# A change to a kernel

A Trainium2 kernel in raw Bass. Each change is traced through the code before it is run; then its result is given, and at the end why.

## The inputs

From the reference program:

~~~python
D_MODEL = 2048
BATCH = 1
SEQ = 512
DEPTH = 1
D_M = D_MODEL
N_M_HEADS = 8
M_V_DIM = D_M // N_M_HEADS
M_QK_DIM = M_V_DIM // 2
D_QK = N_M_HEADS * M_QK_DIM
D_G = D_MODEL
N_G_HEADS = 8
G_DIM = D_G // N_G_HEADS
D_MIX = D_M + D_G
CHUNK = 128
CONV_W = 4
EPS = 1e-6
COL_SIZES = (D_QK, D_QK, D_M, D_M, D_M, N_M_HEADS, N_M_HEADS, D_G, D_G, D_G)
D_IN = sum(COL_SIZES)
_first_inputs = first_inputs
_narrow_inputs = first_inputs
DEPTH_2 = 2
N_META = 16
D_MIX_2 = D_MODEL
CONV_W_2 = D_MIX_2 // 4
CONV_K = 31
HEAD_DIM = 64
N_HEADS = (D_MIX_2 // 2) // HEAD_DIM
N_KV = 4
GROUP = N_HEADS // N_KV
ATT_W = N_HEADS * HEAD_DIM
KV_W = N_KV * HEAD_DIM
WINDOW = 128
BLOCK = 128
ROT_DIM = HEAD_DIM // 4
ROPE_THETA = 500000.0
LRU_W = D_MIX_2 // 4
LRU_HEADS = 8
LRU_HEAD_DIM = LRU_W // LRU_HEADS
LRU_CONV_K = 4
LRU_C = 8.0
IN_WIDTHS = (CONV_W_2, CONV_W_2, CONV_W_2,
             ATT_W, KV_W, KV_W, ATT_W,
             LRU_W, LRU_W)
IN_TOTAL = sum(IN_WIDTHS)
LN_EPS = 1e-5
def setup_inputs(seed=0):
    out = dict(first_inputs(seed))
    for name, value in second_inputs(seed + 1).items():
        if name != "x":
            out[name + "_2"] = value
    return out
def setup_inputs(seed=0):
    import zlib
    import numpy as np
    out = dict(_drawn_inputs(seed))
    spreads = {}
    factors = {'ln_in_g_2': 2.855,
     'conv_dw_b_2': 8.0,
     'conv_ln_g_2': 52.567,
     'conv_ln_b_2': 53.044,
     'conv_pw_b_2': 38.531,
     'attn_sinks_2': 47.819,
     'lru_conv_b_2': 7.919,
     'lru_ba_2': 196.26,
     'lru_bx_2': 64.0,
     'ln_in_b_2': 3.76}
    for name, (base, spread) in spreads.items():
        noise = np.random.default_rng([zlib.crc32(name.encode()), seed]).standard_normal(out[name].shape)
        drawn = base * np.exp(spread * noise) if base else spread * noise
        out[name] = __import__('jax').numpy.asarray(drawn.astype(out[name].dtype))
    for name, factor in factors.items():
        out[name] = (out[name] * factor).astype(out[name].dtype)
    return out
~~~

## The kernel

This version passes the check below. Parts that the changes do not touch are left out, as marked.

~~~python
from contextlib import ExitStack
import numpy as np
import concourse.bass as bass
from concourse import mybir
F32 = mybir.dt.float32
F32R = mybir.dt.float32r
ACT = mybir.ActivationFunctionType
ALU = mybir.AluOpType
AX = mybir.AxisListType
ds = bass.ds
P = 128
D = 2048
KT = D // P
S = 512
ST = S // P
H = 8
# ... lines 17 to 26 left out
L = NM + S
# ... lines 28 to 51 left out
U_OUT_G = U_SGU + 3 * PLAIN
PLAIN_G = 2
U_OUT_M = U_OUT_G + PLAIN_G
U_LAYER = U_OUT_M + 9
# ... lines 56 to 75 left out
O_K, O_V, O_K2, O_GRP, O_CG, O_PW, O_OUT = 0, 1, 2, 3, 19, 21, 22
H0 = NM + S // 2
COLS = (slice(0, H0), slice(H0, L))
REAL = slice(NM, L)
REAL_COLS = (slice(NM, H0), slice(H0, L))
TOKS = (slice(0, S // 2), slice(S // 2, S))
# ... lines 82 to 101 left out
def program(nc, a, out):
# ... lines 103 to 115 left out
    with ExitStack() as ctx:
        base = (nc.sbuf_base + 31) // 32 * 32
        limit = nc.sbuf_top
# ... lines 119 to 121 left out
            def take(self, name, shape, dt=F32):
                size = 4
                for n in shape[1:]:
                    size *= n
                t = nc.alloc_sbuf_tensor_at(name, shape, dt, offset=self.at)
                self.at += (size + 31) // 32 * 32
                assert self.at <= limit, (name, self.at - limit)
                return t
        r0 = Region(base)
        ps = ctx.enter_context(nc.psum_tensor("ps", [P, 8, 512], F32))
# ... lines 132 to 149 left out
        at = r0.take("a_t", [P, ST, H])
# ... lines 151 to 159 left out
        acc = nc.alloc_sbuf_tensor_at("acc", [P, KT, S], F32, offset=ym_at)
# ... lines 161 to 213 left out
        zz_at = rc.at
        zz = rc.take("z_silu_m", [P, 2, S])
        vf = nc.alloc_sbuf_tensor_at("v_feature_major", [P, 2, S], F32, offset=zz_at)
        bc = rc.take("gate_bc", [P, 2, S])
        pj_at = rc.at
        pj = rc.take("p_tiles", [P, 5 * 256])
        sq = nc.alloc_sbuf_tensor_at("square", [P, 2, S], F32, offset=pj_at)
# ... lines 221 to 224 left out
        tmp = ro.take("out_tmp", [P, 2, S])
        r2 = Region(big)
        res = r2.take("residual", [P, KT, L])
        y2_at = r2.at
        y2 = r2.take("y_layer", [P, KT, L])
        work2 = r2.at
# ... lines 231 to 233 left out
        v2_at = rr.at
        v2 = rr.take("v_tokens", [P, 3, L])
        hole = v2_at + NKV * HD * 4
        mo = nc.alloc_sbuf_tensor_at("meta_out", [P, NM], F32, offset=hole)
        vm = nc.alloc_sbuf_tensor_at("v_meta_pair", [P, P], F32, offset=hole + NM * 4)
        rot = nc.alloc_sbuf_tensor_at("rotation", [P, P], F32, offset=hole + (NM + P) * 4)
# ... lines 240 to 242 left out
        shape_at = rr.at
# ... lines 244 to 248 left out
        assert rr.at <= y2_at, rr.at - y2_at
        chi = nc.alloc_sbuf_tensor_at("c_high", [P, CT, L], F32R, offset=big)
        clo = nc.alloc_sbuf_tensor_at("c_low", [P, CT, L], F32R, offset=big + CT * L * 4)
        cgt = nc.alloc_sbuf_tensor_at("c_gate_silu", [P, CT, L], F32, offset=big + 2 * CT * L * 4)
# ... lines 253 to 261 left out
        wa = nc.alloc_sbuf_tensor_at("w_a_diag", [P, P], F32, offset=tri_at)
        wx = rw.take("w_x_diag", [P, P])
        ma0 = rw.take("first_mask", [P, NM + BLK])
        assert L * 4 <= PW * 4 and 3 * L * 4 <= 2 * PW * 4
        rcv = nc.alloc_sbuf_tensor_at("r_conv", [P, L], F32, offset=work2)
        rga = nc.alloc_sbuf_tensor_at("r_gate_a", [P, L], F32, offset=work2 + L * 4)
        rth = nc.alloc_sbuf_tensor_at("r_tanh", [P, L], F32, offset=work2 + 2 * L * 4)
        rgs = t1
        rn = Region(ro.at)
        S3G = big + 77888
        wt_g = nc.alloc_sbuf_tensor_at("w_sum_out", [P, KH, P], F32, offset=S3G + 2 * BLOCK)
        pq_g = nc.alloc_sbuf_tensor_at("product_copy_out", [P, SH], F32, offset=S3G + 2 * BLOCK + KH * P * 4)
        u2_g = nc.alloc_sbuf_tensor_at("partial_copy_out", [P, SH], F32, offset=S3G + 2 * BLOCK + KH * P * 4 + SH * 4)
        assert S3G + 2 * BLOCK + KH * P * 4 + 2 * SH * 4 <= limit
        sf_g = {n: nc.alloc_sbuf_tensor_at(f"out_sum{n}", [P, KH, SH], F32, offset=o)
                for n, o in ((B_S3, S3G + BLOCK), (B_S2, ym_at + 2 * BLOCK), (B_S1, ym_at + 3 * BLOCK), (B_S4, rn.at))}
        sblk_g = dict(sblk)
        sblk_g[B_S3] = (nc.alloc_sbuf_tensor_at("out_s3_high", [P, KH, SH], F32R, offset=S3G),
                        nc.alloc_sbuf_tensor_at("out_s3_low", [P, KH, SH], F32R, offset=S3G + BLOCK))
        mnat = nc.alloc_sbuf_tensor_at("meta_natural", [NM, D], F32, offset=rn.at)
        lrb = rn.take("norm_scale_bc", [P, L])
        tmp2 = rn.take("out_tmp_layer", [P, 2, L])
        mub = rn.take("norm_mean_bc", [P, L])
        dif = rn.take("norm_difference", [P, L])
        dsq = rn.take("norm_square", [P, L])
        dsum = rn.take("norm_sum", [P, L])
        dsqs = rn.take("norm_square_sum", [P, L])
# ... lines 289 to 294 stand in the diff
        rn.at = (rn.at + 31) // 32 * 32
        pst = rn.take("out_stats", [P, ST, 8, 6])
        pmv = rn.take("out_mean_var", [P, ST, 2])
        prs = rn.take("out_deviation", [P, ST, 1])
        wh2 = nc.alloc_sbuf_tensor_at("w_high_last", [P, 4, 4, 256], F32R, offset=big)
        wl2 = nc.alloc_sbuf_tensor_at("w_low_last", [P, 4, 4, 256], F32R, offset=big + 4 * 4 * 256 * 4)
        assert 2 * 4 * 4 * 256 * 4 <= KT * L * 4
        htok = nc.alloc_sbuf_tensor_at("h_tokens", [P, ST, D], F32, offset=y2_at)
# ... lines 303 to 309 left out
        evac = sem("evac")
# ... lines 311 to 337 left out
        acc_in, tmp_used, meta_in, meta_tr, meta_ok = (
            sem("acc_in"), sem("tmp_used"), sem("meta_in"), sem("meta_tr"), sem("meta_ok"))
# ... lines 340 to 366 left out
        span = lambda n: COLS if n < LAYERS else REAL_COLS
# ... lines 368 to 385 left out
        def _(sp):
            passed_blocks = 0
            def load(U, src, pair=None, wide=256):
                for j in range(4):
                    sp.wait_ge(lo_ready, 4 * U + passed_blocks - 3 + j)
                    for i in range(2):
                        if pair:
                            sp.dma_start(raw[:, j, :, i * P:(i + 1) * P], pair[i](j, slice(0, 4))).then_inc(raw_full[j], 16)
                        else:
                            sp.dma_start(raw[:, j, 2 * i:2 * i + 2, 0:wide], src(j, slice(2 * i, 2 * i + 2))).then_inc(raw_full[j], 16)
# ... lines 396 to 399 left out
            for j in range(4):
                for i, c in enumerate((C_I, C_F)):
                    sp.dma_start(raw[:, j, :, i * GW:(i + 1) * GW], cols(w_in, c, GW)(j, slice(0, 4))).then_inc(raw_full[j], 16)
# ... lines 403 to 424 left out
            for j in range(4):
                sp.wait_ge(lo_ready, done(S_END - 1, B_S4 if j == 3 else B_S3))
                for i in range(2):
                    sp.dma_start(raw[:, j, 2 * i:2 * i + 2, :], cols(w_out, 0, row=KT)(j, slice(2 * i, 2 * i + 2))).then_inc(raw_full[j], 16)
# ... lines 429 to 437 left out
            for j in range(4):
                sp.wait_ge(lo_ready, done(S_GEND - 1, B_S4 if j == 3 else B_S3))
                for i in range(2):
                    sp.dma_start(raw[:, j, 2 * i:2 * i + 2, :], cols(w_out, 0)(j, slice(2 * i, 2 * i + 2))).then_inc(raw_full[j], 16)
# ... lines 442 to 477 left out
        def _(pool):
# ... lines 479 to 511 left out
            def gates(h):
                pool.wait_ge(den_max, h)
                pool.dma_start(bc[:], gate_rows[ds(h, 1)].squeeze(0).partition_broadcast(P)).then_inc(bc_in, 16)
# ... lines 515 to 523 left out
            for j in range(2):
                pool.dma_start(acc[:, 4 * j:4 * j + 4, :], x_t[:, 4 * j:4 * j + 4, :]).then_inc(acc_in, 16)
# ... lines 526 to 528 left out
            pool.dma_start(acc[:, 8:16, :], x_t[:, 8:16, :]).then_inc(acc_in, 16)
            pool.wait_ge(s_low, 16)
            pool.dma_start(mnat[:], a["meta_tokens_2"]).then_inc(meta_in, 16)
            def parameters(l):
                row = 0
                for name, n in (("conv_dw_w_2", TAPS * CT), ("conv_dw_b_2", CT), ("conv_ln_g_2", CT), ("conv_ln_b_2", CT),
# ... lines 535 to 539 left out
                    pool.dma_start(prow2[row % P:row % P + n, row // P, :], v[ds(l, 1)].squeeze(0)).then_inc(pl_in, 16)
# ... lines 541 to 544 left out
            for l in range(LAYERS):
# ... lines 546 to 552 left out
                pool.dma_start(small[:, 0:NH], a["attn_sinks_2"][ds(l, 1)].squeeze(0).partition_broadcast(P)).then_inc(sink_in, 16)
                with pool.Fori(0, NKV) as g:
# ... lines 555 to 589 left out
                    pool.wait_ge(evac, 2 * (U_LAYER + N_LAYER * l + O_GRP + 4 * g + 1) + 2)
# ... lines 591 to 606 left out
        def _(pe):
            passed_blocks = 0
            def three(dst, k, w, tok, m, j, kt, first, last):
                wc = slice(m * P, (m + 1) * P)
                pe.matmul(dst, wh[:, j, kt, wc], xh[:, k, tok], start=first, stop=False)
                pe.matmul(dst, wh[:, j, kt, wc], xl[:, k, tok], start=False, stop=False)
                return pe.matmul(dst, wl[:, j, kt, wc], xh[:, k, tok], start=False, stop=last)
            def three_t(dst, k, tok, j, kt, first, last):
                pe.matmul(dst, xh[:, k, tok], wh[:, j, kt, :], start=first, stop=False)
                pe.matmul(dst, xl[:, k, tok], wh[:, j, kt, :], start=False, stop=False)
                return pe.matmul(dst, xh[:, k, tok], wl[:, j, kt, :], start=False, stop=last)
            def begin(U, m):
                if not (isinstance(U, int) and U == 0):
                    pe.wait_ge(evac, 2 * U + m - 1)
# ... lines 621 to 625 left out
            def arrive(U, m, j, fill, k=None):
                if m == 0:
                    pe.wait_ge(lo_ready, 4 * U + passed_blocks + j + 1)
                    pe.wait_ge(x_ready, fill + 4 * (j + 1))
            def unit(U, fill, wide=False, after=(None, None), mid=(None, None), hook=None, tok=slice(0, S), real=(False, False)):
                for m in range(2):
                    begin(U, m)
                    for j in range(4):
                        arrive(U, m, j, fill)
                        for kt in range(4):
# ... lines 636 to 638 left out
                            elif wide:
                                for q in range(2):
                                    last = three(ps[:, 2 * m + q, 0:LH], k, None, slice(q * LH, (q + 1) * LH), m, j, kt, k == 0, k == KT - 1)
                            else:
                                last = three(ps[:, m, :], k, None, tok, m, j, kt, k == 0, k == KT - 1)
                        end_piece(U, m, j, last)
                        if j == 1 and mid[m]:
                            mid[m]()
                        if hook:
# ... lines 648 to 654 stand in the diff
                        for j in range(4):
                            if i == 0:
                                arrive(U, m, j, fill)
                                if m == 1 and later:
                                    pe.wait_ge(x_ready, fill + later + 4 * (j + 1))
                            for kt in range(4):
                                k = 4 * j + kt
# ... lines 662 to 667 stand in the diff
            pe.wait_ge(ident_in, 16)
            for i in range(ST):
                pe.wait_ge(part_in[i], 16)
                for g in range(4):
                    if i and g == 0:
                        pe.wait_ge(tr_act_free, i)
                    elif i:
# ... lines 675 to 701 left out
            for j in range(4):
                pe.wait_ge(lo_ready, j + 1)
                for kt in range(4):
                    k = 4 * j + kt
                    pe.wait_ge(x_ready, k + 1)
                    for w, x in ((wh, xh), (wh, xl), (wl, xh)):
                        last = pe.matmul(ps[0:2 * GW, 0, :], w[:, j, kt, 0:2 * GW], x[:, k, 0:S], start=(k == 0 and w is wh and x is xh),
                                         stop=(k == KT - 1 and w is wl))
                        if k == 0 and w is wl:
# ... lines 711 to 719 left out
            def mix(h, row_bank, bank):
# ... lines 721 to 725 left out
                for c in range(2):
                    for n in range(ST):
                        last = pe.matmul(ps[:, bank + c, n * P:(n + 1) * P], vn[:, n, c * P:(c + 1) * P],
                                         wst[:, ds(h, 1), :], start=True, stop=True)
                last.then_inc(sgu_done, 1)
            def unit_blocks(s, banks, slots, hook=None):
                a_, c_, b_ = banks
                dst = {B_A11: a_, B_A12: c_, B_S2: a_, B_S1: b_, B_S3: a_, B_S4: b_, B_A22: a_}
                for i in range(7):
# ... lines 735 to 741 left out
                    if i == B_S1:
                        pe.wait_ge(c21, s + 1)
                        pe.wait_ge(evac, 2 * U_OUT_G)
# ... lines 745 to 775 left out
            pe.wait_ge(evac, 2 * U_OUT_G - 1)
# ... lines 777 to 793 left out
            with pe.Fori(0, H) as h:
# ... lines 795 to 826 left out
                for u, hook in enumerate((None, scores, values, squares)):
                    unit_blocks(s + u, banks_mlstm(u), [(7 * u + i) % 4 for i in range(7)], hook)
# ... lines 829 to 842 left out
            def norm_mean(n, q):
                c = span(n)[q]
                pe.wait_ge(ln_local, 2 * n + q + 1)
                pe.matmul(ps[:, 4 + q, 0:c.stop - c.start], ones[:], dif[:, c], start=True, stop=True).then_inc(ln_mean, 1)
# ... lines 847 to 850 left out
            def product(U, m, bank, tok, fill=None, end=None, hook=None):
                dst = ps[:, bank, 0:tok.stop - tok.start]
                for j in range(4):
                    if fill is not None:
                        arrive(U, m, j, fill)
                    for kt in range(4):
                        k = 4 * j + kt
                        last = three(dst, k, None, tok, m, j, kt, k == 0, k == KT - 1)
                    if end:
# ... lines 860 to 866 stand in the diff
                        free(m)
                    product(U, m, banks[m], tok, fill, lambda j, last: end_piece(U, m, j, last), hook)
            def finish(n, U, fill, toks):
                unit_half(U, fill, toks[0], (0, 2))
                for m in range(2):
                    begin(U + 1, m)
                    def end(j, last):
                        if j == 3:
                            last.then_inc(half_done, 1)
                    product(U + 1, m, 1 + 2 * m, toks[0], fill, end)
                def stats(i):
                    if i == 3:
                        norm_mean(n, 0)
                    if i == 5:
                        norm_var(n, 0)
                for m in range(2):
                    product(U + 1, m, 2 * m, toks[1], None, lambda j, last: end_piece(U + 1, m, j, last), stats)
                unit_half(U + 2, fill, toks[1], (1, 3), lambda m: pe.wait_ge(half_evac, 2 * n + m + 1))
            with pe.Fori(0, 6) as d:
                unit(U_OUT_M + d, 2 * KT, tok=slice(NM, L))
            finish(0, U_OUT_M + 6, 2 * KT, (slice(NM, H0), COLS[1]))
            def sum_features(src, n, bank, parts):
                for d in range(n):
                    for q, c in enumerate(parts):
                        last = pe.matmul(ps[:, bank + q, 0:c.stop - c.start], ones[:], src(d)[:, c],
                                         start=(d == 0), stop=(d == n - 1))
                return last
            for l in range(LAYERS):
                U = U_LAYER + N_LAYER * l
                fill0 = (3 + 3 * l) * KT
# ... lines 897 to 911 stand in the diff
                        pe.transpose(ps[:, 4, 0:P], prow2[:, 0, :], ident[:])
                        pe.transpose(ps[:, 5, 0:ROWS_L2], prow2[0:ROWS_L2, 1, :], ident[0:ROWS_L2, 0:ROWS_L2]).then_inc(pl_tr, 1)
                unit_half(U + O_K2, fill, COLS[1], (1, 2), hook=parameters)
                def rotate_k():
                    pe.wait_ge(evac, 2 * (U + O_K2) + 2)
                    pe.wait_ge(shape_in, 48 * (l + 1))
                    pe.wait_ge(pl_ok, l + 1)
# ... lines 919 to 922 left out
                unit(U + O_GRP, fill, wide=True, hook=lambda n: rotate_k() if n == 1 else None, real=(real, real))
                def group(g, ending=None):
# ... lines 925 to 927 left out
                    def rotate(t):
                        if t == 0:
                            pe.wait_ge(evac, 2 * V + 2)
# ... lines 931 to 935 left out
                        for q, c in enumerate(parts):
                            last = pe.matmul(ps[:, 4 + 2 * t + q, 0:c.stop - c.start], rot[:], qrw[:, t, c], start=True, stop=True)
                        last.then_inc(rot_mm, 1)
                    def score(i, n):
                        q = qrw[:, i // 2, :]
                        bank = 4 + n % 2
# ... lines 942 to 947 left out
                        last = pe.matmul(ps[:, bank, 0:w], q[:, tq:tq + BLK], kz[:, i % 2, max(n - 1, 0), 0:w],
                                         start=True, stop=True)
                        if n == 0 and not real:
                            last = pe.matmul(ps[:, bank, 160:160 + NM], q[:, 0:BLK], kz[:, i % 2, 0, 0:NM],
# ... lines 952 to 969 left out
                    def meta_queries(c):
                        y = y2[:, ds(Y_ATT + 2 * g + c, 1), S:S + NM].squeeze(1)
                        return pe.matmul(ps[:, 6, 3 * BLK + 2 * NM:3 * BLK + 3 * NM], vm[:], y, start=True, stop=True)
                    def value_pair(c):
# ... lines 974 to 985 left out
                        y = y2[:, ds(Y_ATT + 2 * g + c, 1), 0:S].squeeze(1)
# ... lines 987 to 1005 left out
                    def behind(first):
                        def hook(n):
                            n += first
                            if n == 8:
                                rotate(0)
                                rotate(1)
                            elif n >= 11:
                                step(n - 11)
# ... lines 1014 to 1043 left out
                for t in range(CT):
                    if t < 2:
                        pe.wait_ge(evac, 2 * (U + O_PW) - 1 + t)
# ... lines 1047 to 1070 left out
            for n in range(6):
                W = U + O_OUT + n
                for m in range(2):
                    begin(W, m)
                    for j in range(4):
                        arrive(W, m, j, fill + KT)
                        for i in range(2):
                            tok = NM + (2 * m + i) * P
# ... lines 1079 to 1088 left out
                    if m == 0:
                        if n == 0:
                            pe.wait_ge(evac, 2 * (U + O_PW) + 2)
# ... lines 1092 to 1095 left out
            for e, i in ((0, 0), (0, 1), (1, 0), (1, 1), (0, 2), (1, 2), (0, 3), (1, 3)):
                w_hi, w_lo = ((wh, wl), (wh2, wl2))[e]
                tok = slice(NM + i * P, NM + (i + 1) * P)
# ... lines 1099 to 1112 left out
        def _(act):
            passed_blocks = landed_blocks = 0
            def high(U, j):
                act.wait_ge(raw_full[j], 32 * U + landed_blocks + 32)
                if not (isinstance(U, int) and U == 0):
                    act.wait_ge(piece_used, 4 * U + passed_blocks - 3 + j)
                act.activation(wh[:, j], raw[:, j], ACT.Copy).then_inc(hi_ready, 1)
# ... lines 1120 to 1124 left out
            def take(U, m, dst, src, fn=ACT.Copy, **kw):
                passed(U, m)
                act.activation(dst, src, fn, **kw).then_inc(evac, 1)
# ... lines 1128 to 1130 left out
            def gate_high(j):
                act.wait_ge(raw_full[j], 32)
                act.activation(wh[:, j, :, 0:2 * GW], raw[:, j, :, 0:2 * GW], ACT.Copy).then_inc(hi_ready, 1)
# ... lines 1134 to 1154 left out
            act.activation(par[:, 1, 0:ROWS1], ps[:, 1, 0:ROWS1], ACT.Copy).then_inc(par_ok, 1)
# ... lines 1156 to 1164 left out
            act.activation(li[:], ps[0:H, 0, :], ACT.Identity, bias=small[0:H, 60:61]).then_inc(evac, 2)
# ... lines 1166 to 1173 left out
            def high_block(s, i, slot, free):
# ... lines 1175 to 1182 left out
                act.wait_ge(piece_used, free)
                act.activation(whb[:, slot], weight(s, i), ACT.Copy).then_inc(hi_ready, 1)
            def keep_p1(s, banks):
                act.wait_ge(piece_used, done(s, B_A11))
                act.wait_ge(c22, s + 1)
                act.activation(pq_at(s)[:], ps[:, banks[0], 0:SH], ACT.Copy).then_inc(pq_ok, 1)
            def keep_u2(s, banks):
                act.wait_ge(piece_used, done(s, B_S2))
                act.wait_ge(c12, s + 1)
                act.activation(u2_at(s)[:], ps[:, banks[0], 0:SH], ACT.Copy).then_inc(u2_ok, 1)
            def keep_q5(s, banks):
                act.wait_ge(piece_used, done(s, B_S1))
                act.wait_ge(c11, s + 2)
                act.activation(pq_at(s)[:], ps[:, banks[2], 0:SH], ACT.Copy).then_inc(pq_ok, 1)
# ... lines 1197 to 1205 left out
            def split_high(n, src, blocks=sblk):
                for q in range(2):
                    k = slice(4 * q, 4 * q + 4)
                    act.activation(blocks[n][0][:, k, :], src[:, k, :], ACT.Copy).then_inc(s_high, 1)
            act.sem_inc(c21, 1)
            for h in range(PLAIN):
# ... lines 1212 to 1247 left out
                if h == 0:
# ... lines 1249 to 1253 left out
                    act.activation(at[:].rearrange("p i h -> p (i h)"), ps[:, 7, 0:ST * H], ACT.Copy).then_inc(at_ok, 1)
# ... lines 1255 to 1281 left out
            def fill_piece(j, src, to):
                for k in (4 * j, 4 * j + 2):
                    act.activation(xh[:, k:k + 2, to], src[:, k:k + 2, :], ACT.Copy).then_inc(xh_done, 2)
# ... lines 1285 to 1364 left out
            for d in range(PLAIN_G):
                U = U_OUT_G + d
                for m in range(2):
                    act.wait_ge(tmp_used, 2 * d + m + 1)
                    take(U, m, tmp[:, m, :], ps[:, m, :])
# ... lines 1370 to 1382 left out
            for e in range(8 - PLAIN_G):
# ... lines 1384 to 1391 left out
                if s + 1 < S_GEND:
                    high_block(s + 1, B_A11, SLOT_G[B_A11], done(s, B_S3))
                    high_block(s + 1, B_A12, SLOT_G[B_A12], done(s, B_S4))
                    act.wait_ge(tmp_used, 2 + 2 * PLAIN_G + 2 * e)
                    corner(s, banks, tmp[:, 0, SH:S])
# ... lines 1397 to 1400 left out
                for j in range(3):
                    high(U_OUT_M, j)
                act.wait_ge(piece_used, done(s, B_S4))
                for j in range(2):
                    act.wait_ge(part_in[j], 48)
                    fill_piece(j, yst, slice(NM, L))
                high(U_OUT_M, 3)
                act.wait_ge(piece_used, done(s, B_A22))
                act.wait_ge(tmp_used, 2 + 2 * PLAIN_G + 2 * e)
                corner(s, banks, tmp[:, 0, SH:S])
                for j in range(2, 4):
                    act.wait_ge(part_in[j], 48)
                    fill_piece(j, yst, slice(NM, L))
# ... lines 1414 to 1416 left out
            act.activation(res[:, :, 0:NM], ps[:, 5, 0:KT * NM].rearrange("p (d n) -> p d n", n=NM), ACT.Copy)\
               .then_inc(meta_ok, 1)
            with act.Fori(0, 6) as d:
                for m in range(2):
                    act.wait_ge(tmp_used, 16 + 2 * d + m + 1)
                    take(U_OUT_M + d, m, tmp[:, m, :], ps[:, m, :])
                    if m == 0:
                        for j in range(4):
                            high(U_OUT_M + d + 1, j)
            def norm_mean(n, q):
                act.wait_ge(ln_mean, 2 * n + q + 1)
                c = span(n)[q]
                act.activation(mub[:, c], ps[:, 4 + q, 0:c.stop - c.start], ACT.Copy, scale=1.0 / P).then_inc(mu_ok, 1)
            def norm_root(n, q):
                act.wait_ge(ln_mm, 2 * n + q + 1)
                c = span(n)[q]
                act.activation(lrb[:, c], ps[:, 6 + q, 0:c.stop - c.start], ACT.Sqrt, scale=1.0 / D,
                               bias=small[:, 59:60]).then_inc(ln_rt, 1)
            def norm_tile(n, q, d, split):
                act.wait_ge(ln_t, 2 * KT * n + KT * q + d + 1)
                c = span(n)[q]
                r = res[:, d, c]
                act.activation(y2[:, d, c], r, ACT.Identity, bias=plc(PL_PB + d), scale=plc(PL_PG + d)).then_inc(y_full, 1)
# ... lines 1440 to 1454 stand in the diff
                    act.wait_ge(half_done, 2 * n + m + 1)
                    act.activation(t[:, m, 0:w[0]], ps[:, 1 + 2 * m, 0:w[0]], ACT.Copy).then_inc(half_evac, 1)
                act.activation(small[:, 58:59], small[:, 63:64], ACT.Sqrt)
                norm_mean(n, 0)
                part(4, U + 1)
                high(U + 2, 0)
                norm_root(n, 0)
# ... lines 1462 to 1477 stand in the diff
                real = l + 1 == LAYERS
# ... lines 1479 to 1493 stand in the diff
                act.activation(v2[:, 0:2, 0:256], ps[:, 1, :].rearrange("p (b n) -> p b n", b=2), ACT.Copy)
                take(U + O_V, 0, v2[:, 2, 0:256], ps[:, 3, 0:256])
                act.drain()
                act.dma_start(x_res[:, :, COLS[1]], y2[:, :, COLS[1]]).then_inc(res_out, 16)
                for j in range(4):
                    high(U + O_K2, j)
                take(U + O_V, 1, v2[:, 1:3, H0:L], ps[:, 0, :].rearrange("p (b n) -> p b n", b=2))
                take(U + O_K2, 0, krw[:, 0, COLS[1]], ps[:, 1, 0:L - H0])
                for j in range(4):
                    high(U + O_GRP, j)
                take(U + O_K2, 1, krw[:, 1, COLS[1]], ps[:, 2, 0:L - H0])
                act.wait_ge(pl_tr, l + 1)
                act.activation(pl[:, 0, :], ps[:, 4, 0:P], ACT.Copy)
                act.activation(pl[:, 1, 0:ROWS_L2], ps[:, 5, 0:ROWS_L2], ACT.Copy).then_inc(pl_ok, 1)
# ... lines 1508 to 1516 left out
                def group(gp, s):
# ... lines 1518 to 1521 left out
                    def keys(h):
                        k = krw[s * HD:(s + 1) * HD, ds(gp, 1), :].squeeze(1)
                        z = kz[h * HD:(h + 1) * HD, h]
                        for e in range(3):
                            act.activation(z[:, e, NM:], k[:, NM + e * BLK:NM + (e + 2) * BLK], ACT.Copy)
                        for e in range(3):
                            last = act.activation(z[:, e, 0:NM], k[:, 0:NM], ACT.Copy)
                        return last
                    def values():
                        act.wait_ge(pv_done, A)
                        for q in range(2):
                            act.activation(vz[:, 2 * q:2 * q + 2, :], v2[:, 1:3, ds(H0 * q + HD * g, HD)], ACT.Copy)
                        v = v2[0:NM, 0, ds(HD * g, HD)]
                        act.activation(vm[0:NM, 0:HD], v, ACT.Copy)
                        act.activation(vm[32:32 + NM, HD:2 * HD], v, ACT.Copy).then_inc(vz_ready, 1)
# ... lines 1537 to 1548 left out
                    def turned(i, n):
                        o = i % 2 * 32
                        y = y2[o:o + NM, ds(Y_ATT + 2 * g + i // 2, 1), :].squeeze(1)
                        act.wait_ge(pt_done, 4 * A + 4 * i + n + 1)
                        if n == 0:
                            if i >= 2:
                                act.wait_ge(pv_done, A + i - 1)
                            if not real:
                                act.activation(y[:, S:S + NM], ps[0:NM, 6, 3 * BLK:3 * BLK + NM], ACT.Copy)
                        if n == 1 and i == 2 and not real:
                            meta_out(0)
                        act.activation(y[:, n * BLK:(n + 1) * BLK], ps[0:NM, 6, 0:BLK], ACT.Copy)
                        if n == 0:
                            act.activation(pts[i % 2][:, 0:BLK], ps[:, 6, 2 * BLK:3 * BLK], ACT.Copy).then_inc(pt_evac, 1)
                        else:
                            act.activation(pts[i % 2][:, (2 * n - 1) * BLK:(2 * n + 1) * BLK], ps[:, 6, BLK:3 * BLK], ACT.Copy)\
                               .then_inc(pt_evac, 1)
                    def meta_out(c):
                        act.wait_ge(o_taken, 2 * G + c)
                        act.activation(mo[:], ps[:, 6, 3 * BLK + 2 * NM:3 * BLK + 3 * NM], ACT.Copy).then_inc(mo_ready, 1)
# ... lines 1569 to 1652 left out
                for d in range(CT):
# ... lines 1654 to 1656 left out
                    act.activation(chi[:, d, cc], y2[:, Y_CONV + d, cc], ACT.Copy).then_inc(cn_hi, 1)
# ... lines 1658 to 1665 left out
                for t in range(CT):
# ... lines 1667 to 1669 left out
                    if t % 2:
                        ins.then_inc(evac, 1)
# ... lines 1672 to 1674 left out
                for t in range(CT):
                    act.wait_ge(y_conv, CT * l + t + 1)
                    act.activation(xh[:, Y_CONV + t, cc], y2[:, Y_CONV + t, cc], ACT.Copy).then_inc(xh_done, 1)
# ... lines 1678 to 1680 left out
                def out_unit(d):
                    for m in range(2):
                        act.wait_ge(tmp_used, 36 + 2 * d + m + 1)
# ... lines 1684 to 1691 left out
            def residual_tokens(n):
                act.wait_ge(ht_done, n + 1)
                for e in range(2):
                    k = 2 * OUT_ORDER[n] + e
                    act.activation(htok[:, :, k * P:(k + 1) * P], ps[:, 4 + 2 * (n % 2) + e, :].rearrange("p (i n) -> p i n", i=ST),
                                   ACT.Copy, scale=ALPHA).then_inc(ht_evac, 1)
# ... lines 1698 to 1704 left out
            for j in range(4):
                act.wait_ge(raw_full[j], 32 * W + landed_blocks + 32)
                act.activation(wh2[:, j], raw[:, j], ACT.Copy).then_inc(hi_ready, 1)
# ... lines 1708 to 1712 left out
        def _(dve):
            passed_blocks = 0
            def low(U, j):
                dve.wait_ge(hi_ready, 4 * U + passed_blocks + j + 1)
                dve.tensor_tensor(wl[:, j], raw[:, j], f(wh[:, j]), ALU.subtract).then_inc(lo_ready, 1)
# ... lines 1718 to 1869 left out
            for h in range(PLAIN):
# ... lines 1871 to 1879 left out
                dve.wait_ge(evac, 2 * U + 2)
# ... lines 1881 to 1891 left out
                dve.wait_ge(evac, 2 * (U + 1) + 2)
# ... lines 1893 to 1908 left out
                dve.wait_ge(evac, 2 * (U + 2) + 2)
# ... lines 1910 to 2065 left out
            def fill_piece(j, src, to, base):
                for k in (4 * j, 4 * j + 2):
                    dve.wait_ge(xh_done, base + k + 2)
# ... lines 2069 to 2075 left out
            def spread(k, c=slice(0, L)):
# ... lines 2077 to 2083 left out
            def norm_local(n, q):
                c = span(n)[q]
                dve.drain()
                dve.scalar_tensor_tensor(dif[:, c], dsum[:, c], 1.0 / KT, res[:, 0, c], ALU.mult, ALU.add).then_inc(ln_local, 1)
                dve.tensor_tensor(dsq[:, c], dsum[:, c], dsum[:, c], ALU.mult)
                dve.drain()
                dve.scalar_tensor_tensor(dsqs[:, c], dsq[:, c], -1.0 / KT, dsqs[:, c], ALU.mult, ALU.add)
                if n == 0:
                    dve.drain()
                    dve.scalar_tensor_tensor(dsqs[:, c], ssum[:, c], LN_EPS, dsqs[:, c], ALU.mult, ALU.add)
# ... lines 2094 to 2106 left out
            def norm_scale(n, q):
                dve.wait_ge(ln_rt, 2 * n + q + 1)
                dve.reciprocal(lrb[:, span(n)[q]], lrb[:, span(n)[q]])
                dve.drain()
            def norm_tiles(n, q, split, beside):
                c = span(n)[q]
                for d in range(KT + 2 if split else KT):
                    if d < KT:
                        if d % 4 == 0:
                            dve.drain()
                        dve.tensor_tensor(res[:, d, c], res[:, d, c], lrb[:, c], ALU.mult).then_inc(ln_t, 1)
                        if d + AHEAD < KT:
                            center(n, q, d + AHEAD)
                    if split and d >= 2:
                        e = d - 2
# ... lines 2122 to 2128 stand in the diff
                        dve.wait_ge(evac, 2 * U + s + 1)
                    else:
                        dve.wait_ge(half_evac, 2 * n + s - 1)
                    add(12 + s, s % 2, 0)
                norm_local(n, 0)
                norm_spread(n, 0)
                low(U + 2, 0)
# ... lines 2136 to 2174 stand in the diff
                for m in range(2):
                    dve.wait_ge(evac, 2 * U + m + 1)
                    dve.tensor_tensor(acc[:, k + m, :], acc[:, k + m, :], tmp[:, m, :], ALU.add).then_inc(tmp_used, 1)
            def add_blocks(s, k):
                dve.wait_ge(c21, s + 2)
                dve.drain()
                if k == 8:
                    dve.wait_ge(acc_in, 48)
                for m in range(2):
                    dve.tensor_tensor(acc[:, k + m, :], acc[:, k + m, :], tmp[:, m, :], ALU.add).then_inc(tmp_used, 1)
# ... lines 2185 to 2195 left out
            for d in range(PLAIN_G):
# ... lines 2197 to 2200 left out
                else:
                    for i, n in enumerate((B_S3, B_S1, B_S2)):
# ... lines 2203 to 2213 left out
            for e in range(8 - PLAIN_G):
# ... lines 2215 to 2219 left out
                out_11(s, banks, tmp[:, 0, 0:SH])
                low_block(s, B_S4, SLOT_G[B_S4])
                low_block(s, B_A22, SLOT_G[B_A22])
                if s + 1 < S_GEND:
                    sum_1(s + 1)
                    out_22(s, banks, tmp[:, 1, SH:S])
# ... lines 2226 to 2228 left out
                    out_12(s, banks, tmp[:, 1, 0:SH])
# ... lines 2230 to 2235 left out
                low(U_OUT_M, 0)
                out_22(s, banks, tmp[:, 1, SH:S])
                low(U_OUT_M, 1)
                out_12(s, banks, tmp[:, 1, 0:SH])
                for j in range(4):
                    fill_piece(j, yst, slice(NM, L), 2 * KT)
                    if j == 1:
                        low(U_OUT_M, 2)
                        low(U_OUT_M, 3)
                add_blocks(s, 14)
            dve.memset(dsum[:], 0.0)
            dve.memset(dsqs[:], 0.0)
            dve.memset(ssum[:, NM:L], 0.0)
            dve.memset(ssum[:, 0:NM], (1.0 - EPS) * D / P)
# ... lines 2250 to 2258 stand in the diff
                dve.tensor_scalar(r[:, ct], dst, par[:, 0, ds(PR_FINAL + k, 1)], None, ALU.mult)
                dve.tensor_tensor(dsq[:, ct], dst, dst, ALU.mult)
                dve.drain()
                dve.tensor_tensor(ssum[:, ct], ssum[:, ct], dsq[:, ct], ALU.add)
                spread(r, c)
            dve.wait_ge(meta_ok, 1)
            lows(U_OUT_M + 1)
            for m in range(2):
                add_m(0, m)
            with dve.Fori(1, 6) as d:
# ... lines 2269 to 2275 stand in the diff
            dve.memset(wx[:], 0.0)
            dve.drain()
            dve.sem_inc(pads_ok, 1)
            dve.sem_inc(s_taken, 2)
            for l in range(LAYERS):
                U = U_LAYER + N_LAYER * l
                real = l + 1 == LAYERS
                cols, banks = shape_of(real)
                cc = REAL if real else slice(0, L)
# ... lines 2285 to 2314 left out
                with dve.Fori(0, NKV) as g:
# ... lines 2316 to 2356 left out
                    def attended(c):
# ... lines 2358 to 2360 left out
                        dve.wait_ge(evac, 2 * (V + 2) + c + 1)
# ... lines 2362 to 2415 left out
                    dve.wait_ge(evac, 2 * (V + 3) + 1)
# ... lines 2417 to 2447 left out
                    dve.wait_ge(evac, 2 * (V + 3) + 2)
# ... lines 2449 to 2474 left out
                for t in range(CT):
                    dve.wait_ge(pw_done, CT * l + t + 1)
                    if t == CT - 1:
                        dve.wait_ge(evac, 2 * (C + 1) + 2)
# ... lines 2479 to 2483 left out
                def add(d, m):
                    dve.wait_ge(evac, 2 * (U + O_OUT + d) + m + 1)
                    gather(2 * d + m, m, cc)
                def gather(k, m, c):
                    dst = res[:, ds(k, 1), :].squeeze(1)
                    dve.scalar_tensor_tensor(dst[:, c], dst[:, c], ALPHA, tmp2[:, m, 0:c.stop - c.start], ALU.mult, ALU.add)\
                       .then_inc(tmp_used, 1)
                    spread(dst, c)
# ... lines 2492 to 2503 left out
            def add_tokens(n, i0, i1, d, e):
                w = slice(256 * d, 256 * (d + e))
                bank = ps[:, n, 0:256 * e * (i1 - i0)].rearrange("p (i n) -> p i n", i=i1 - i0)
# ... lines 2507 to 2512 left out
            for n in range(6):
# ... lines 2514 to 2516 left out
                add_tokens(0, 0, 2, OUT_ORDER[n], 1).then_inc(evac, 1)
                lows(W + 1)
                dve.wait_ge(piece_used, 4 * W + passed_blocks + 4)
                add_tokens(1, 2, 4, OUT_ORDER[n], 1).then_inc(evac, 1)
# ... lines 2521 to 2585 left out
~~~

## The check

Each version is built for the chip and then run in the instruction-level simulator with its race detector on. The run must end, and the outputs must be finite and agree with the reference within bounds. A version can fail by a data race, a semaphore race, a deadlock, NaN or inf, wrong values, a read of memory that it has not written, or a refusal by the build. The simulator fills memory that was never written with NaN and refuses most reads of bytes that still belong to an earlier tile.

## Change 1, to the kernel above

~~~diff
--- before.py
+++ after.py
@@ -289,6 +289,8 @@
         ssum = rn.take("rms_square_sum", [P, L])
         prow2 = rn.take("par_rows_layer", [P, 2, P])
         csq = nc.alloc_sbuf_tensor_at("c_square", [P, CT, L], F32, offset=big + 3 * CT * L * 4)
+        accl = nc.alloc_sbuf_tensor_at("acc_late", [P, 4, S // 2], F32, offset=(rn.at + 31) // 32 * 32)
+        assert rn.at + 32 + 8 * S <= limit
         gbc = nc.alloc_sbuf_tensor_at("out_scale_bc", [P, D], F32, offset=ro.at + L * 4)
         bbc = nc.alloc_sbuf_tensor_at("out_bias_bc", [P, D], F32, offset=ro.at + L * 4 + D * 4)
         assert ro.at + L * 4 + 2 * D * 4 <= rn.at
@@ -648,7 +650,7 @@
                             hook(4 * m + j)
                     if after[m]:
                         after[m]()
-            def unit_tokens(U, fill, first_token, groups, after=(None, None), later=None):
+            def unit_tokens(U, fill, first_token, groups, after=(None, None), later=None, hook=None):
                 for m in range(2):
                     begin(U, m)
                     for i, (dst, tok) in enumerate(groups[m]):
@@ -662,6 +664,8 @@
                                 last = three_t(dst, k, slice(tok, tok + P), j, kt, k == 0, k == KT - 1)
                             if i == len(groups[m]) - 1:
                                 end_piece(U, m, j, last)
+                            if hook:
+                                hook(m, i, j)
                     if after[m]:
                         after[m]()
             tok1 = [[(ps[:, m, i * 256:(i + 1) * 256], (2 * m + i) * P) for i in range(2)] for m in range(2)]
@@ -860,7 +864,7 @@
                         end(j, last)
                     if hook:
                         hook(4 * m + j)
-            def unit_half(U, fill, tok, banks, free=None, hook=None):
+            def unit_half(U, fill, tok, banks, free=None, hook=None, begin=begin):
                 for m in range(2):
                     begin(U, m)
                     if free:
@@ -897,15 +901,15 @@
                 fill = fill0 + KT
                 real = l + 1 == LAYERS
                 parts = (REAL,) if real else (slice(0, LH), slice(LH, L))
-                def stats(i):
-                    if i == 3:
+                def stats(m, i, j):
+                    if (m, i, j) == (0, 2, 0):
                         norm_mean(l, 1)
-                    if i == 6:
+                    if (m, i, j) == (0, 2, 3):
                         norm_var(l, 1)
-                unit_half(U + O_K, fill0, COLS[0], (0, 2), hook=stats)
+                unit_half(U + O_K, fill0, COLS[0], (0, 2), begin=lambda V, m: pe.wait_ge(evac, 2 * V - 3 + m))
                 unit_tokens(U + O_V, fill0, 0, [
                     [(ps[:, 1, 0:256], 0), (ps[:, 1, 256:512], NM), (ps[:, 3, 0:256], NM + P)],
-                    [(ps[:, 0, 0:256], H0), (ps[:, 0, 256:512], H0 + P)]], later=KT)
+                    [(ps[:, 0, 0:256], H0), (ps[:, 0, 256:512], H0 + P)]], later=KT, hook=stats)
                 def parameters(i):
                     if i == 3:
                         pe.wait_ge(pl_in, 16 * 12 * (l + 1))
@@ -1440,15 +1444,17 @@
                 if split:
                     act.activation(xh[:, d, c], r, ACT.Identity, bias=plc(PL_PB + d), scale=plc(PL_PG + d))\
                        .then_inc(xh_done, 1)
-            def finish(n, U, base, t, toks, K=None):
+            def finish(n, U, base, t, toks, K):
                 w = [toks[q].stop - toks[q].start for q in range(2)]
                 def part(s, V):
                     act.wait_ge(tmp_used, base + s + 1)
                     bank = (0, 2, 1, 3, 0, 2, 1, 3)[s]
-                    take(V, s % 2, t[:, s % 2, 0:w[s // 4]], ps[:, bank, 0:w[s // 4]])
+                    take(V, s % 2, (tmp2 if s >= 4 else t)[:, s % 2, 0:w[s // 4]], ps[:, bank, 0:w[s // 4]])
                 part(0, U)
                 for j in range(4):
                     high(U + 1, j)
+                if n == 0:
+                    act.activation(accl[:], acc[:, 12:16, TOKS[1]], ACT.Copy)
                 part(1, U)
                 for m in range(2):
                     act.wait_ge(tmp_used, base + 2 + m + 1)
@@ -1462,16 +1468,14 @@
                 for j in range(1, 4):
                     high(U + 2, j)
                 part(5, U + 1)
-                for d in range(4):
-                    norm_tile(n, 0, d, K is not None)
+                for d in range(KT):
+                    if 4 <= d < 8:
+                        high(K, d - 4)
+                    norm_tile(n, 0, d, True)
                 part(6, U + 2)
-                for d in range(4, 8):
-                    if K is not None:
-                        high(K, d - 4)
-                    norm_tile(n, 0, d, K is not None)
+                high(K + 1, 0)
                 part(7, U + 2)
-                for d in range(8, KT):
-                    norm_tile(n, 0, d, K is not None)
+                high(K + 1, 1)
             finish(0, U_OUT_M + 6, 28, tmp, TOKS, U_LAYER)
             for l in range(LAYERS):
                 U = U_LAYER + N_LAYER * l
@@ -1479,15 +1483,13 @@
                 cols, banks = shape_of(real)
                 cc = REAL if real else slice(0, L)
                 take(U + O_K, 0, krw[:, 0, COLS[0]], ps[:, 0, 0:H0])
-                norm_mean(l, 1)
-                high(U + O_V, 0)
-                high(U + O_V, 1)
-                norm_root(l, 1)
                 high(U + O_V, 2)
                 high(U + O_V, 3)
                 take(U + O_K, 1, krw[:, 1, COLS[0]], ps[:, 2, 0:H0])
                 act.drain()
                 act.dma_start(x_res[:, :, COLS[0]], y2[:, :, COLS[0]]).then_inc(res_out, 16)
+                norm_mean(l, 1)
+                norm_root(l, 1)
                 for d in range(KT):
                     norm_tile(l, 1, d, True)
                 passed(U + O_V, 0)
@@ -2122,7 +2124,7 @@
                         dve.wait_ge(xh_done, (3 + 3 * n + q) * KT + e + 1)
                         dve.tensor_tensor(xl[:, e, c], y2[:, e, c], f(xh[:, e, c]), ALU.subtract).then_inc(x_ready, 1)
                     beside(d)
-            def finish(n, U, add, K=None):
+            def finish(n, U, add, K):
                 lows(U + 1)
                 for s in range(4):
                     if s < 2:
@@ -2136,39 +2138,28 @@
                 dve.drain()
                 for d in range(AHEAD):
                     center(n, 0, d)
+                norm_scale(n, 0)
                 for j in range(1, 4):
                     low(U + 2, j)
-                norm_scale(n, 0)
                 def beside(d):
-                    if d == 0:
-                        dve.wait_ge(evac, 2 * U + 3)
-                        add(14, 0, 1)
-                    if d == 3:
-                        dve.wait_ge(evac, 2 * U + 4)
-                        add(15, 1, 1)
-                    if d == 5:
-                        dve.wait_ge(evac, 2 * U + 5)
-                        add(12, 0, 1)
-                    if d in (6, 7, 8, 9) and K is not None:
+                    if d in (6, 7, 8, 9):
                         low(K, d - 6)
-                    if d == 10:
-                        dve.wait_ge(evac, 2 * U + 6)
-                        add(13, 1, 1)
-                    if d == 12:
-                        norm_local(n, 1)
-                norm_tiles(n, 0, K is not None, beside)
+                norm_tiles(n, 0, True, beside)
+                for i, (k, m) in enumerate(((14, 0), (15, 1), (12, 0), (13, 1))):
+                    dve.wait_ge(evac, 2 * U + 3 + i)
+                    add(k, m, 1)
+                    if i < 2:
+                        low(K + 1, i)
+                    if i == 1:
+                        low(K + 1, 2)
+                        low(K + 1, 3)
+                norm_local(n, 1)
                 norm_spread(n, 1)
-                if K is not None:
-                    low(K + 1, 0)
-                    low(K + 1, 1)
                 dve.drain()
                 for d in range(AHEAD):
                     center(n, 1, d)
                 norm_scale(n, 1)
-                if K is not None:
-                    low(K + 1, 2)
-                    low(K + 1, 3)
-                norm_tiles(n, 1, K is not None, lambda d: None)
+                norm_tiles(n, 1, True, lambda d: None)
             dve.drain()
             dve.memset(small[:, 59:60], LN_EPS * EPS).then_inc(tmp_used, 2)
             def add(U, k):
@@ -2250,9 +2241,9 @@
             def add_m(d, m):
                 dve.wait_ge(evac, 2 * (U_OUT_M + d) + m + 1)
                 gather(2 * d + m, m)
-            def gather(k, m, t=slice(0, S), c=slice(0, L)):
-                dst = acc[:, ds(k, 1), t].squeeze(1)
-                dve.tensor_tensor(dst, dst, tmp[:, m, 0:t.stop - t.start], ALU.add).then_inc(tmp_used, 1)
+            def gather(k, m, t=slice(0, S), c=slice(0, L), late=False):
+                dst = accl[:, k - 12, :] if late else acc[:, ds(k, 1), t].squeeze(1)
+                dve.tensor_tensor(dst, dst, (tmp2 if late else tmp)[:, m, 0:t.stop - t.start], ALU.add).then_inc(tmp_used, 1)
                 ct = slice(NM + t.start, NM + t.stop)
                 dve.drain()
                 r = res[:, ds(k, 1), :].squeeze(1)
@@ -2269,7 +2260,7 @@
                 lows(U_OUT_M + d + 1)
                 for m in range(2):
                     add_m(d, m)
-            finish(0, U_OUT_M + 6, lambda k, m, q: gather(k, m, TOKS[q], COLS[q]), U_LAYER)
+            finish(0, U_OUT_M + 6, lambda k, m, q: gather(k, m, TOKS[q], COLS[q], q == 1), U_LAYER)
             dve.drain()
             dve.memset(small[:, 16:41], 1.0)
             dve.memset(wa[:], 0.0)
~~~

### Trace

1. Hunks in order.
 - Allocation: new `accl` [P, 4, 256] F32 (4096 bytes) after `rn.at`, with an assert.
 - PE `unit_tokens`: gains `hook(m, i, j)`.
 - PE `unit_half`: gains a `begin` parameter.
 - PE layer start: `stats` (norm_mean(l,1), norm_var(l,1)) moves from unit O_K to unit O_V; O_K gets a `begin` waiting `evac >= 2V-3+m`.
 - ACT `finish`: parts s>=4 go to `tmp2`; `accl` is copied from `acc`; norm tiles and highs are reordered.
 - ACT layer start: `high(U+O_V,0/1)` moves into finish; norm_mean/norm_root(l,1) move after the O_K takes.
 - DVE `finish`: the adds of half 1 move after `norm_tiles(n,0)`; lows move.
 - DVE `gather`: `late` reads `accl` and `tmp2`.

2. Space for `accl`. The offset is rn.at rounded up to 32, size 4*256*4 = 4096 = 8*S. The assert `rn.at + 32 + 8*S <= limit` covers it. Yet the next lines show `rn.at = (rn.at + 31)//32*32`, then `pst = rn.take("out_stats", ...)`, so `pst`, `pmv`, `prs` share these bytes. Their sizes: 4*8*6*4 = 768, 32 and 16 bytes. They hold final output statistics, used after the layers; `accl` is read only in finish(0). Many semaphore steps lie between. Closed.

3. `tmp2` in the first finish. It is taken after `lrb` in Region `rn = Region(ro.at)`. `mnat` [NM, D] sits at rn's start: 8192 bytes on 16 partitions, covering `lrb` (L=528, 2112 bytes), `tmp2` (2*528*4 = 4224) and part of `mub`. `mnat` is read by PE transposes before `meta_ok`. ACT itself makes `res[:, :, 0:NM]` from bank 5 and increments `meta_ok`, so the transposes finished before. Could `sf_g[B_S4]` at rn.at also be live? It belongs to the earlier blocks, before U_OUT_M. `accl`, at the end of the region, may overlap `sf_g[B_S4]` too: KH*SH*4 = 8*256*4 = 8192 bytes from rn.at, while lrb, tmp2, mub, dif, dsq already pass 8192. No overlap.

4. Other tenants of the `accl` bytes. Whether they overlap rn's end cannot be formed from printed lines, but the earlier ones are read before finish. Later, DVE's meta work, U_OUT_M adds with tmp_used waits and six units pass, and ACT waits on them. The accl write is after many `tmp_used` waits. Ordered.

5. Is `acc[:, 12:16, TOKS[1]]` final when copied? acc in is DMA plus the `add_blocks` calls by DVE, add_blocks(s, 14) the last, which increment tmp_used. U_OUT_M's units d = 0..5 gather 2d+m = 0..11, and finish adds 12..15. ACT's copy follows `part(0)`, which waits `tmp_used >= 29`. Count: the initial 2, plus 16 in total before U_OUT_M (8 units, giving 2*8), so 18 minus... the wait `16 + 2d + m + 1` admits the add two back. At base 28, s=0 needs 29: the add of k=10 done. All add_blocks finished. Closed. Why a copy? `acc` lies at ym_at and the bytes are presumably overwritten by early norm tiles: `y2`. The DVE write for half 0 uses acc at TOKS[0], other columns, so no race with the copy.

6. Who orders `accl`'s write before DVE's read? DVE waits `evac >= 2U+3` before add(14,0,1): ACT's part(4) on the same queue, later than the copy. ACT completes in FIFO order, and its evac increments from part(1) onwards follow. Closed.

7. tmp_used and evac counts. DVE half-0 adds give four, half-1 four; base 28: part(4) waits 33 → needs fewer adds than before? Parts: s=0 waits 29, s=1 30, m=0/1 31/32, part(4) 33, part(5) 34, part(6) `base+7` = 35, part(7) 36. Totals before finish: the s=2 wait 31 means add s=0 done, so the first add is tmp_used 31 and the four half-0 adds reach 34. Part(4) at 33 and part(5) at 34 pass without half-1 adds. Part(6) at 35 requires add(14,0,1), done after norm_tiles(0,0).

8. Deadlock test around part(6). DVE norm_tiles(0, split) runs d to 17; at e it waits `xh_done >= 3*KT+e+1` from ACT norm_tile, all 16 of which precede part(6). ACT `high(K, d-4)` at d=4..7 waits raw_full and `piece_used >= 4K-3+j`: piece use of unit U+2 (K = U_OUT_M+9, so U+2 = K-1). Unit U+2 on PE is `unit_half(U+2, toks[1], (1,3))`, with `end_piece` on both m; piece j is presumably released at m=1. PE needs: begin(U+2, m) waits evac >= 2(U+2)+m-1 = 2U+3 (m=0), part(4); 2U+4, part(5). Both are before the norm tiles. Free waits half_evac 1, 2, done. low(U+2, j) comes before norm_tiles on DVE. norm_scale(0) now precedes low(U+2,1..3): it waits ln_rt, given by ACT norm_root after `high(U+2,0)`; norm_root needs ln_mm from PE norm_var(0) at hook i==5 of the U+1 second half, m=1, j=1. That runs on weights of U+1, lows issued earlier. No cycle: ACT's highs 1..3 for U+2 need piece_used of U+1, also delivered by PE then.

9. PE norm_mean(l,1) at (0,2,0) of O_V. O_K first: begin waits evac >= 2V-3+m with V = K: 2K-3 = 2U+3, 2K-2 = 2U+4, i.e. parts 4, 5. O_K writes banks 0, 2; part(4) evacuates bank 0 at s=4 and part(5) bank 2. Right: the bank list is (0,2,1,3,0,2,1,3). O_K weights: low(K) at d=6..9, high at d=4..7 — DVE's low waits hi_ready, ACT high issued before norm_tile 4, and DVE d=6 has issued ln_t through tile 6. x of half 0: fill0, x_ready from norm_tiles. O_K's PE work needs no part(6).
 Then O_V: begin(U+O_V, m=0) waits `evac >= 2(K+1)-1` = 2K+1, meaning O_K's take 0. Banks 1 and 3 of O_V's m=0: parts 6 and 7 precede that take. Fine.

10. ACT tail: part(6) waits PE U+2 m=0 and tmp_used 35; high(K+1, 0) waits piece_used of O_K piece 0, then part(7) waits tmp_used 36. DVE: add(14), low(K+1,0), add(15), ... low(K+1,0) waits hi_ready of high(K+1,0), after part(6), which needs add(14): done. Then add(15) waits evac 2U+4: done earlier; gives 36. low(K+1,1) needs high(K+1,1), after part(7), needing 36: done, since i=1 adds before low. At i==1 also low(K+1,2), low(K+1,3): need ACT high(U+O_V,2/3), after take(O_K,0), which waits pass0_done of O_K, fine: O_K runs on lows(K), done. PE reaches O_K end? piece_used for O_K j all delivered without more DVE. Then DVE i=2 waits evac 2U+5 (part 6): done. No cycle.

11. ACT take(O_K,1), DMA, then norm_mean(l,1) waits ln_mean from PE's hook at O_V (0,2,0): group i=0 with arrive over all j, needs lows(K+1,0..3): all issued by i==1, before. x_ready for half 0: present; `later` applies only for m==1. But group i=2 for m=0 is tokens NM+P..NM+2P = 144..272 = H0, half 0 only. ln_local(1) comes from DVE after the adds. PE begin for O_V m=0 waits take(O_K,0): done. norm_var at (0,2,3) waits on DVE norm_spread after ACT mu_ok: ACT norm_mean comes first. Release of O_V pieces at m=0 is not needed. Closed.

12. Statistics banks: norm_mean q=1 uses bank 5, norm_var bank 7; O_V uses 0, 1, 3. No clash. Accumulation order in a bank is separate.

13. For l=0 the layer-end finish in `LAYERS` loops: `finish(...)` with n=l+1 may be called when l+1 < LAYERS, through left-out lines. K has become mandatory; DEPTH_2 = 2, so a call with K is expected on that path. There t is likely tmp2 already; half-1 parts use tmp2 [P,2,L] in both cases, the same slots. The final layer uses `add_tokens`, not finish. For n=1, `gather(k, m, c)` reads tmp2: consistent. Its banks and evac offsets match.

14. tmp2 write by part(4) with tmp slot reuse: no prior reader of tmp2 in n=0; for n=1 slot 0's reader is add s=2, tmp_used base+5, and part(4) waits base+5, matching.

15. x buffers: norm_tile(0, 0, d) writes xh columns [0:H0] for d up to 15 before part(6), and waits ln_t only. Who still reads xh? Unit U+2 of PE reads toks[1]: for n=0 slice(H0, L) — different columns. U+1's second half also toks[1]. Unit U+1's first half on toks[0] ended before ln_mean. Closed. norm_tile writes y2, whose region at y2_at may hold `acc`'s late half; accl guards it, while DVE's half-0 adds, ending before norm_local(0), precede. For q=1 the write of `r[:, ct]` goes to res. dst for late is accl, and `dsq`, `spread(r, c)` remain. center(0,0,d) touches half 0 of res only, but late gather writes res half 1, disjoint.

16. The riskiest new access is the late read of `accl`/`tmp2`, closed by `dve.wait_ge(evac, 2 * U + 3 + i)`. The next risk is the interleaved lows, which step 10 closes. The layer call of finish and `passed` are left out. The forecast is that the version passes.

Verdict before the run: it passes the check (chance of passing: 76 in 100).

### Result

The version passed the check.

## Why change 1 passed

A near version read memory that it had not written, or went out of bounds:

~~~text
RuntimeError: Attempt to read data for sbuf tensor out_tmp_112 (id: 69) accessed memory that's potentially conflicting with
  - y_layer_114 (line 126, 
~~~

From that version to this one:

~~~diff
--- before.py
+++ after.py
@@ -1450,5 +1450,5 @@
                     act.wait_ge(tmp_used, base + s + 1)
                     bank = (0, 2, 1, 3, 0, 2, 1, 3)[s]
-                    take(V, s % 2, t[:, s % 2, 0:w[s // 4]], ps[:, bank, 0:w[s // 4]])
+                    take(V, s % 2, (tmp2 if s >= 4 else t)[:, s % 2, 0:w[s // 4]], ps[:, bank, 0:w[s // 4]])
                 part(0, U)
                 for j in range(4):
@@ -2244,5 +2244,5 @@
             def gather(k, m, t=slice(0, S), c=slice(0, L), late=False):
                 dst = accl[:, k - 12, :] if late else acc[:, ds(k, 1), t].squeeze(1)
-                dve.tensor_tensor(dst, dst, tmp[:, m, 0:t.stop - t.start], ALU.add).then_inc(tmp_used, 1)
+                dve.tensor_tensor(dst, dst, (tmp2 if late else tmp)[:, m, 0:t.stop - t.start], ALU.add).then_inc(tmp_used, 1)
                 ct = slice(NM + t.start, NM + t.stop)
                 dve.drain()
~~~

The place most likely to break was the late half of the first `finish`. `norm_tiles(n, 0, True, beside)` now runs before the half-1 adds, and ACT's `norm_tile` writes `y2[:, d, c]` for all sixteen tiles before `part(6, U + 2)`. `y2` spans `[P, KT, L]`, and its bytes overlie older buffers.

The near version kept the late partial products in `tmp`. Its message names a read of `out_tmp`, the tensor allocated as `tmp`, conflicting with `y_layer`, which is `y2`. The differing lines are the two that choose the buffer. The reader is likely the DVE add in `gather`, and the conflicting writer `norm_tile`; the message as printed names the tensors, not the instructions.

In this version `(tmp2 if s >= 4 else t)` and `(tmp2 if late else tmp)` move both ends to `tmp2`, taken in `rn` from `ro.at`, after `tmp`; the passing assert `rr.at <= y2_at` does not speak of it. `accl` does the same for the accumulator, filled by ACT before `part(1, U)`. `dve.wait_ge(evac, 2 * U + 3 + i)` orders both writes before the DVE reads. The deciding rule, that most reads of bytes which still belong to one tensor are refused when made as another's, comes from the check and the message.

On a chip. No chip run of this version is shown, and a pass in the simulator leaves that open.

The trace in hindsight. The forecast was right. Steps 6, 8 and 15 carry it: ordering by `evac`, no wait cycle, and `accl` guarding the accumulator from `y2`. The trace never stated that `tmp` itself lies under `y2`, the near version's fault; step 15 mentions only `acc`.

Step 7's count holds. The memset's `then_inc(tmp_used, 2)`, sixteen adds before `U_OUT_M` and twelve in its six units make 30 before `finish`, so the four half-0 adds bring the count to 34, and part(4) at 33 and part(5) at 34 pass without half-1 adds. Had part(5) needed add(14, 0, 1), there would have been a deadlock, since that add follows `norm_tiles(n, 0, True, beside)`, which waits on the norm tiles that ACT issues after part(5). Step 8's "Both are before the norm tiles" holds too.

To carry over. When an overlapped-memory kernel delays reads past the writes of a later tensor, check every buffer those reads use, the staging buffer as well as the accumulator, for bytes under the new tensor.
